# A change to a kernel

A Trainium2 kernel in Tile. Each change is traced through the code before it is run; then its result is given, and at the end why.

## The inputs

From the reference program:

~~~python
D_MODEL = 1024
BATCH = 1
SEQ = 1024
DEPTH = 1
MEM_LEN = 256
N_MIXERS = 4
GROUP_WIDTH = D_MODEL // N_MIXERS
DIL_HEADS = 4
DIL_HEAD_DIM = GROUP_WIDTH // DIL_HEADS
DIL_BRANCHES = ((128, 1), (512, 4), (2048, 16))
ATTN_BLOCK = 128
RET_HEADS = 4
RET_DK = GROUP_WIDTH // RET_HEADS
RET_DV = GROUP_WIDTH // RET_HEADS
RET_CHUNK = 128
GLA_HEADS = 4
GLA_DV = GROUP_WIDTH // GLA_HEADS
GLA_DK = GLA_DV // 2
GLA_GATE_RANK = 16
GLA_TAU = 16.0
GLA_CHUNK = 64
S5_CH = 16
S5_GROUPS = GROUP_WIDTH // S5_CH
S5_STATE = 64
S5_DT_MIN = 1e-3
S5_DT_MAX = 1e-1
MEM_HEADS = 4
MEM_HEAD_DIM = D_MODEL // MEM_HEADS
D_FF = (8 * D_MODEL + 767) // 768 * 256
DEEPNORM_ALPHA = (2 * DEPTH) ** 0.25
DEEPNORM_BETA = (8 * DEPTH) ** -0.25
LN_EPS = 1e-5
NEG_INF = -1e30
D_IN = sum(IN_SIZES)
kernel_name = 'hybrid_dilated_ret_gla_s5_block'
_first_inputs = setup_inputs
_narrow_inputs = setup_inputs
~~~

The reference program's inputs, by name, type and shape:

~~~text
x: float32 [1, 1024, 1024]
mem: float32 [1, 256, 1024]
w_in: float32 [1, 1024, 2832]
ret_gn_g: float32 [1, 256]
gla_w_gate: float32 [1, 16, 128]
gla_b_gate: float32 [1, 128]
gla_gn_g: float32 [1, 256]
s5_a_re: float32 [1, 16, 64]
s5_a_im: float32 [1, 16, 64]
s5_log_dt: float32 [1, 16]
s5_b_re: float32 [1, 16, 64, 16]
s5_b_im: float32 [1, 16, 64, 16]
s5_c_re: float32 [1, 16, 16, 64]
s5_c_im: float32 [1, 16, 16, 64]
s5_d: float32 [1, 16, 16]
s5_w_glu: float32 [1, 256, 256]
s5_b_glu: float32 [1, 256]
w_mix_out: float32 [1, 1024, 1024]
ln_mix_g: float32 [1, 1024]
ln_mix_b: float32 [1, 1024]
w_mem_q: float32 [1, 1024, 1024]
w_mem_kv: float32 [1, 1024, 2048]
w_mem_o: float32 [1, 1024, 1024]
ln_mem_g: float32 [1, 1024]
ln_mem_b: float32 [1, 1024]
w_ff_gate: float32 [1, 1024, 2816]
w_ff_up: float32 [1, 1024, 2816]
w_ff_down: float32 [1, 2816, 1024]
ln_ff_g: float32 [1, 1024]
ln_ff_b: float32 [1, 1024]
~~~

## The kernel

This version passes the check below. Parts that the changes do not touch are left out, as marked.

~~~python
import math
from contextlib import ExitStack
import numpy as np
import concourse.bass as bass
import concourse.tile as tile
from concourse import mybir
F32 = mybir.dt.float32
F32R = mybir.dt.float32r
I32 = mybir.dt.int32
U8 = mybir.dt.uint8
BF16 = mybir.dt.bfloat16
AF = mybir.ActivationFunctionType
ALU = mybir.AluOpType
PSUM = bass.MemoryType.PSUM
P = 128
S = 1024
NT = S // P
D = 1024
KC = D // P
DFF = 2816
NFF = DFF // P
ALPHA = 2.0 ** 0.25
EPS = 1e-5
WCH = 1024
C4 = 37
NPAIR = NFF // 2
NFIRST = 3
HV = ("A11", "A12", "A22", "S1", "S2", "S3", "S4")
SUW = 1024 + 3 * P
class Kernel:
    def __init__(self, ctx, tc, a):
        self.tc, self.nc, self.a, self.es = tc, tc.nc, a, ctx
        self.c4 = ctx.enter_context(tc.tile_pool(name="c4", bufs=C4))
        self.cst = ctx.enter_context(tc.tile_pool(name="cst", bufs=1))
        self.sp = ctx.enter_context(tc.tile_pool(name="sp", bufs=4))
        self.wp = ctx.enter_context(tc.tile_pool(name="wp", bufs=1))
        self.psx = ctx.enter_context(ExitStack())
        self.ps = self.psx.enter_context(tc.tile_pool(name="ps", bufs=2, space=PSUM))
        dr = ctx.enter_context(tc.tile_pool(name="ydr", bufs=1, space=bass.MemoryType.DRAM))
        self.ydr = [dr.tile([P, 1024], F32, tag=f"ydr{k}", name=f"ydr{k}") for k in range(9)]
        self.sur = [dr.tile([P, SUW], F32, tag=f"sur{k}", name=f"sur{k}") for k in range(2)]
        dt = lambda n, w: dr.tile([P, w], F32, tag=n, name=n)
# ... lines 43 to 55 left out
    def pin(self, i):
        if self.pinned and self.pe is not None:
            self.order(i, self.pe)
        self.pe = i
        return i
    def mm(self, *a, **k):
        return self.pin(self.nc.tensor.matmul(*a, **k))
    def tp(self, out, in_):
        return self.pin(self.nc.tensor.transpose(out, in_, self.ident))
    def bank(self, s, n=512):
        return self.ps.tile([P, n], F32, tag="ps", name=self.nm(s))
    def tr(self, s):
        return self.ps.tile([P, 4, P], F32, tag="tr", name=self.nm(s))
    def two(self, s):
        return self.ps.tile([P, 1024], F32, tag="pd", name=self.nm(s))
    def next_w(self, ahead=3):
        while self.wq and len(self.wi) <= ahead:
            self.wi.append(self.loadw(*self.wq.pop(0)))
        return self.wi.pop(0)
    def item(self, name, gen, srcs):
        self.items.append((name, gen, srcs))
        self.wq += [q if isinstance(q, tuple) else (q,) for q in srcs]
    def fill(self, limit):
        while True:
            if self.fg is None:
                if self.fi > limit:
                    return None
                self.fg = self.items[self.fi][1]
            try:
                return next(self.fg)
            except StopIteration:
                self.fg = None
                self.fi += 1
    def weave(self, mixer, limit, rate=1.0):
        at = {it[0]: i for i, it in enumerate(self.items)}
# ... lines 91 to 104 left out
    def nm(self, s):
        self.n += 1
        return f"{s}{self.n}"
    def const(self, name, shape, dt=F32, pool=None):
        t = (pool or self.cst).tile(shape, dt, tag=name, name=self.nm(name))
        self.nc.sync.dma_start(t, self.a[name])
        return t
    def big(self, s, dt=F32):
        t = self.c4.tile([P, 1024], dt, tag="c4", name=self.nm(s))
        i = self.nc.gpsimd.memset(t[:, 0:2].bitcast(F32), 0.0)
        if self.touch is not None:
            self.order(i, self.touch)
        self.touch = i
        return t
    def half(self, s, dt=F32):
        return self.sp.tile([P, 512], dt, tag="t2", name=self.nm(s))
    def small(self, s, shape, dt=F32, bufs=4):
        return self.sp.tile(shape, dt, tag=s, name=self.nm(s), bufs=bufs)
    def split(self, hi, lo, src):
        return (self.nc.scalar.copy(out=hi, in_=src),
                self.nc.vector.tensor_tensor(out=lo, in0=src, in1=hi.bitcast(F32), op=ALU.subtract))
    def split_all(self, parts):
        for hi, lo, src in parts:
            self.nc.scalar.copy(out=hi, in_=src)
        for hi, lo, src in parts:
            self.last = self.nc.vector.tensor_tensor(out=lo, in0=src, in1=hi.bitcast(F32), op=ALU.subtract)
    def loadw(self, src, n=1024):
        raw = self.wp.tile([P, WCH], F32, tag="wraw", name=self.nm("wraw"), bufs=3)
        load = self.nc.sync.dma_start(raw[:, :n], src)
        hi = self.wp.tile([P, WCH], F32R, tag="whi", name=self.nm("whi"), bufs=4)
        lo = self.wp.tile([P, WCH], F32R, tag="wlo", name=self.nm("wlo"), bufs=4)
        self.last_load = (load, *self.split(hi[:, :n], lo[:, :n], raw[:, :n]))
        return hi[:, :n], lo[:, :n]
    def gate(self, ins, anchor):
        self.tc.add_manual_dep(ins.ins, anchor.ins.name, mybir.DependencyInfo(
            mybir.DependencyClass.Sync, mybir.DependencyReason.DATA), reason="late")
        return ins
    def order(self, ins, before):
        self.tc.add_manual_dep(ins.ins, before.ins.name, mybir.DependencyInfo(
            mybir.DependencyClass.NoSync, mybir.DependencyReason.DATA), reason="order")
        return ins
    def mm3(self, out, l, r, start, stop, **k):
        mm = self.mm
        mm(out, l[0], r[0], start=start, stop=False, **k)
        mm(out, l[0], r[1], start=False, stop=False, **k)
        mm(out, l[1], r[0], start=False, stop=stop, **k)
    def copy(self, out, in_):
        self.alt ^= 1
        if self.alt:
            return self.nc.scalar.copy(out=out, in_=in_)
        return self.nc.vector.tensor_copy(out, in_)
# ... lines 156 to 183 left out
    def bcast_row(self, name):
        t = self.big(name)
        self.gate(self.nc.sync.dma_start(t, self.a[name]), self.last)
        return t
    def residual(self, x, sl, i, ps, scale):
        if i == 0:
            self.acc[id(x)] = self.small("lnacc", [P, 8], bufs=9)
        a = self.acc[id(x)]
        return self.nc.vector.scalar_tensor_tensor(out=x[:, sl], in0=x[:, sl], scalar=scale, in1=ps, op0=ALU.mult,
                                                   op1=ALU.add, accum_out=a[:, i:i + 1])
    def layer_norm(self, x, g, b, n):
        nc = self.nc
        m = self.small("lnm", [P, 1])
        nc.vector.tensor_reduce(out=m, in_=self.acc.pop(id(x))[:, :n], axis=mybir.AxisListType.X, op=ALU.add)
        nc.vector.tensor_scalar(out=m, in0=m, scalar1=-1.0 / D, scalar2=None, op0=ALU.mult)
        sq = self.half("sq").bitcast(BF16)
        v = self.small("lnv", [P, 1])
        nc.scalar.activation(out=sq, in_=x, func=AF.Square, bias=m, scale=1.0, accum_out=v)
        nc.vector.tensor_scalar(out=v, in0=v, scalar1=1.0 / D, scalar2=EPS, op0=ALU.mult, op1=ALU.add)
        rs = self.rsqrt(v, 1, "ln")
        nc.vector.scalar_tensor_tensor(out=x, in0=x, scalar=m, in1=g, op0=ALU.add, op1=ALU.mult)
        nc.vector.scalar_tensor_tensor(out=x, in0=x, scalar=rs, in1=b, op0=ALU.mult, op1=ALU.add)
# ... lines 206 to 232 left out
    def transpose_x(self, x, dst, tt):
        c0 = (tt % 4) * P
        for q in range(2):
            ps = self.tr("xt")
            for k in range(4):
                kk = 4 * q + k
                self.tp(ps[:, k, :], x[:, kk * P:(kk + 1) * P])
            self.split_all([[d[2 * q + kp].rearrange("p (k t) -> p k t", k=2)[:, :, c0:c0 + P] for d in dst]
                            + [ps[:, 2 * kp:2 * kp + 2, :]] for kp in range(2)])
    def new_xT(self, s, ks=range(4)):
        return [{k: self.big(s, F32R) for k in ks} for _ in range(2)]
    @staticmethod
    def kT(xT, k):
        return [x[k // 2][:, (k % 2) * 512:(k % 2) * 512 + 512] for x in xT]
    def mem_load(self):
        m = [[], []]
        for i in range(2):
            raw = self.wp.tile([P, WCH], F32, tag="wraw", name=self.nm("wraw"), bufs=3)
            self.gate(self.nc.sync.dma_start(raw[:, :1024], self.a["memT"][i]), self.last)
            hi, lo = self.big("memh", F32R), self.big("meml", F32R)
            self.split(hi, lo, raw[:, :1024])
            m[0].append(hi)
            m[1].append(lo)
        self.memT = m
# ... lines 257 to 281 left out
    def load_y(self, k):
        raw = self.big("yraw")
        self.gate(self.nc.sync.dma_start(raw, self.ydr[k]), self.late)
        return raw
    def mix_pre(self, hf, anchor):
        raw = [self.big("yraw") for _ in range(2)]
        for k in range(4, 8):
            self.gate(self.nc.sync.dma_start(raw[k // 2 - 2][:, (k % 2) * 512:(k % 2) * 512 + 512],
                                             self.ydr[k][:, hf * 512:(hf + 1) * 512]), anchor)
        self.yT.append(self.new_xT("yT", (2, 3)))
        for k in range(2):
            self.split(self.yT[hf][0][2 + k], self.yT[hf][1][2 + k], raw[k])
    def y_lhs(self, k, tt):
        return [x[:, (tt % 4) * P:(tt % 4 + 1) * P] for x in self.kT(self.yT[tt // 4], k)]
    def mix_part(self, tt, c, w, ks, scale, acc):
        ps = self.bank("mx")
        for k in ks:
# ... lines 299 to 309 left out
    def fill_mixcd(self):
        self.X = []
        for tt in range(NT):
            self.X.append(self.big("X"))
            self.gate(self.nc.sync.dma_start(self.X[tt], self.a["x"][tt]), self.last)
        for c in range(2):
            w = [self.next_w() for _ in range(2)]
            for tt in range(NT):
                yield from self.mix_part(tt, c, w, range(4, 8), ALPHA, False)
# ... lines 319 to 342 left out
    def fill_q(self, hf, h):
        xT = self.x1T[hf]
        q = self.t[f"q{hf}{h}"] = [self.big("q", F32R) for _ in range(2)]
        ps = self.two("q")
        for f in range(2):
            w = self.next_w()
            for k in range(KC):
                self.mm3(ps[:, f * 512:(f + 1) * 512], [x[:, k * P:(k + 1) * P] for x in w], self.kT(xT, k),
                         k == 0, k == KC - 1)
                if f == 1 and k == KC - 1:
                    self.split_all([[x[:, c:c + 512] for x in (*q, ps)] for c in (0, 512)])
                yield 0.65
# ... lines 355 to 357 left out
        ps = [pp[t // 2][:, t % 2, :] for t in range(4)]
# ... lines 359 to 375 left out
    def mem_turn(self, pm):
        pT = [self.big("pT", F32R) for _ in range(2)]
        ps = [self.tr("pt") for _ in range(2)]
        for mt in range(2):
            for t in range(4):
                self.tp(ps[mt][:, t, :], pm[:, t, mt * P:(mt + 1) * P])
        for mt in range(2):
            sl = slice(mt * 512, (mt + 1) * 512)
            self.split(pT[0][:, sl], pT[1][:, sl], ps[mt].rearrange("p a b -> p (a b)"))
        return pT
    def mem_pv(self, pT, h):
        o = [self.big("oT", F32R) for _ in range(2)]
        ps = self.two("pv")
        ps = [ps[:, :512], ps[:, 512:]]
        for dt in range(2):
            for mt in range(2):
                c = h * 256 + dt * P
                self.mm3(ps[dt], [self.V[i][mt][:, c:c + P] for i in range(2)],
                         [x[:, mt * 512:(mt + 1) * 512] for x in pT], mt == 0, mt == 1)
        self.split_all([[x[:, dt * 512:(dt + 1) * 512] for x in o] + [ps[dt]] for dt in range(2)])
        return o
    def mem_heads(self, hf):
# ... lines 398 to 401 left out
        yield f"q{hf}1"
        def scores(h):
            pm[h] = self.mem_scores(self.t.pop(f"q{hf}{h}"), h)
        scores(0)
        yield 6.0
        pT = self.mem_turn(pm.pop(0))
# ... lines 408 to 412 left out
        pT = self.mem_turn(pm.pop(1))
# ... lines 414 to 417 left out
        pT = self.mem_turn(pm.pop(2))
# ... lines 419 to 424 left out
        w, ps = [self.next_w() for _ in range(4)], self.two("wo")
# ... lines 426 to 429 left out
        pT = self.mem_turn(pm.pop(3))
# ... lines 431 to 436 left out
    def xt_new(self, hf):
        if hf:
            self.x1T[1] = self.new_xT("xT")
        else:
            self.xr, self.xv = {}, {}
    def xt(self, t):
        if self.xr is None:
            self.transpose_x(self.X[t], self.x1T[t // 4], t)
        else:
            self.x2_turn(t)
    def x2_turn(self, t):
        th, c0 = t // 4, (t % 4) * P
# ... lines 449 to 460 left out
    def x2_version(self, name, src):
        v = self.xv[name] = [[self.big("xv", F32R) for _ in range(2)] for _ in range(2)]
        for kp in range(2):
            self.split(v[0][kp], v[1][kp], src[kp])
# ... lines 465 to 479 left out
    def o_part(self, ps, oT, w, t, ks):
        for k in ks:
            lhs = [oT[i][k // 2][:, (k % 2) * 512 + t * P:(k % 2) * 512 + t * P + P] for i in range(2)]
            r = [x[:, (k % 2) * 512:(k % 2) * 512 + 512] for x in w[k // 2]]
            self.mm3(ps[:, t * 512:(t + 1) * 512], lhs, r, k == 0, k == KC - 1)
# ... lines 485 to 525 left out
        for hf in range(2):
# ... lines 527 to 535 left out
    def down_sums(self, i):
        nc = self.nc
        raw = [self.big("dw") for _ in range(2)]
        for r, f in zip(raw, (i, i + NPAIR)):
            nc.sync.dma_start(r, self.a["w_down"][f])
        (b11, b12), (b21, b22) = [(q[:, :512], q[:, 512:]) for q in raw]
        for n, o, x, y in (("T1", b11, b12, b11), ("T3", b12, b22, b12), ("T2", b22, b22, b11), ("T4", b21, b21, b22)):
            nc.gpsimd.tensor_tensor(out=o, in0=x, in1=y, op=ALU.subtract)
            nc.sync.dma_start(self.tdr[i][n], o)
    def versions(self, *raws):
        hi = self.wp.tile([P, WCH], F32R, tag="whi", name=self.nm("whi"), bufs=4)
        lo = self.wp.tile([P, WCH], F32R, tag="wlo", name=self.nm("wlo"), bufs=4)
        for c, raw in zip((0, 512), raws) if len(raws) > 1 else ((0, raws[0]),):
            n = raw.shape[-1]
            self.split(hi[:, c:c + n], lo[:, c:c + n], raw)
        return hi, lo
    def gu_stream(self):
        nc, g = self.nc, self.nc.gpsimd
        wt = lambda: self.wp.tile([P, WCH], F32, tag="wraw", name=self.nm("wraw"), bufs=3)
        def load(t, i, q):
            nc.sync.dma_start(t, self.a["w_gu"][i, q])
            return t
        def sub(o, x, y, op=ALU.subtract):
            g.tensor_tensor(out=o, in0=x, in1=y, op=op)
# ... lines 560 to 582 left out
    def more_v(self, n):
        while len(self.vi) < n:
            v = next(self.vs, None)
            if v is None:
                break
            self.vi.append(v)
    def next_v(self, ahead=2):
        self.more_v(ahead + 1)
        return self.vi.pop(0)
    def gu_prod(self, ps, name, start):
        w, x = self.next_v(), self.xv[name]
        for m in range(2):
            for k in range(4):
                c = m * 512 + k * P
                self.mm3(ps[m], [q[:, c:c + P] for q in w], [q[k // 2][:, (k % 2) * 512:(k % 2) * 512 + 512] for q in x],
                         start and k == 0, k == 3, skip_group_check=True)
            yield m
# ... lines 600 to 612 left out
    def gu_rest(self, i, e1, h):
# ... lines 614 to 616 left out
        H = lambda t, m: t[:, m * 512:m * 512 + 512]
        tt = lambda e, o, x, y, op=ALU.add: e.tensor_tensor(out=o, in0=x, in1=y, op=op)
        def finish(t, m, src):
            tt(v, H(t, m), src[m], H(t, m))
            if m == 0:
                nc.scalar.activation(out=H(t, 0), in_=H(t, 0), func=AF.Silu)
            else:
                tt(v, H(t, 0), H(t, 0), H(t, 1), ALU.mult)
# ... lines 625 to 634 left out
        st = lambda n, t: nc.sync.dma_start(d[n], t)
# ... lines 636 to 649 left out
    def down_raw(self, i, an, bn):
        nc, r = self.nc, self.wp.tile([P, WCH], F32, tag="wraw", name=self.nm("wraw"), bufs=3)
        nc.sync.dma_start(r[:, :512], self.hdr[i][an])
        b = self.tdr[i][bn] if bn[0] == "T" else self.a["w_down"][i + (bn[1] == "2") * NPAIR][
            :, (bn[2] == "2") * 512:(bn[2] == "2") * 512 + 512]
        nc.sync.dma_start(r[:, 512:], b)
        return r
    def down_stream(self, names):
        for an, bn in names:
            for i in range(NPAIR):
                yield self.versions(self.down_raw(i, an, bn))
    def ffn(self, out):
# ... lines 662 to 664 left out
        self.ps = self.psx.enter_context(self.tc.tile_pool(name="pf", bufs=8, space=PSUM, reuse_waits="tile"))
        self.bank = lambda s: self.ps.tile([P, 512], F32, tag="b", name=self.nm(s))
# ... lines 667 to 670 left out
        def mid():
            self.xt(7)
            self.g0 = [self.big(n) for n in ("gr", "gr", "gs", "gs")]
            self.x2_sums()
# ... lines 675 to 684 left out
        def more_x(ts):
            for t in ts:
                self.X.append(self.big("X"))
                nc.sync.dma_start(self.X[t], self.xdr[t])
# ... lines 689 to 693 left out
        def keep(i):
            raw = self.down_raw(i, "A22", "T4")
            kept.append([self.big("dv", F32R) for _ in range(2)])
            self.split(*kept[-1], raw)
        def add(x, sl, ps, scale):
            nc.vector.scalar_tensor_tensor(out=x[:, sl], in0=x[:, sl], scalar=scale, in1=ps, op0=ALU.mult, op1=ALU.add)
        def product(ps, start, evict, ahead=()):
            for i in range(NPAIR):
                w = self.next_v()
                if i in ahead:
                    keep(len(kept))
                for j in range(4):
                    self.mm3(ps[j], [q[:, j * P:(j + 1) * P] for q in w], [q[:, 512:] for q in w],
                             start and i == 0, i == NPAIR - 1, skip_group_check=True)
                    if i == NPAIR - 1:
                        evict(j, ps[j])
        def low(j, ps):
            self.residual(X[j], hs[1], 1, ps, 1.0)
            self.last_norm(j, g, b, out, hs)
        def high(j, ps):
            self.residual(X[4 + j], hs[1], 0, ps, 1.0)
            add(X[4 + j], hs[0], ps, ALPHA)
        r, ac = [[self.bank(n) for _ in range(4)] for n in ("dr", "da")]
        product(r, True, lambda j, ps: add(X[j], hs[0], ps, ALPHA))
        product(ac, True, lambda j, ps: self.residual(X[j], hs[0], 0, ps, 1.0))
        more_x(range(4, 8))
        product(ac, False, lambda j, ps: add(X[j], hs[1], ps, ALPHA), (1, 4, 7, 10))
        r = [self.bank("dr") for _ in range(4)]
        product(r, True, lambda j, ps: add(X[4 + j], hs[1], ps, ALPHA), (1, 4, 7, 10))
        product(r, False, low, (2, 5, 8))
        product(ac, False, high)
        for j in range(4):
            ps = self.bank("dn")
# ... lines 727 to 730 left out
    def load_xk(self, k, eng):
# ... lines 732 to 734 left out
        for hf in range(2):
            sl = slice(hf * 512, (hf + 1) * 512)
            i = (eng.dma_start(raw[:, sl], self.a["xT"][k][:, sl]), nc.scalar.copy(out=self.xh[k][:, sl], in_=raw[:, sl]),
                 nc.vector.tensor_tensor(
                     out=self.xl[k][:, sl], in0=raw[:, sl], in1=self.xh[k][:, sl].bitcast(F32), op=ALU.subtract))
# ... lines 740 to 744 left out
    def chain(self, ins):
        if self.prev is not None:
            for i, e in zip(ins, self.prev):
                self.order(i, e)
        self.prev = ins
    def xm(self, k, sl):
        return [self.xh[k][:, sl], self.xl[k][:, sl]]
    def proj_first(self):
        self.xh, self.xl = [None] * KC, [None] * KC
        self.prev, self.w0 = None, []
        self.pinned = True
        acc = [self.two("p0"), self.two("p0"), [self.bank("p0"), self.bank("p0")]]
        acc = [[a[:, :512], a[:, 512:]] for a in acc[:2]] + acc[2:]
        warm = self.tr("warm").rearrange("p a b -> p (a b)")
        for _ in range(4):
            self.mm(warm[:, :256], self.zero[:, :P], self.zero[:, :256], start=True, stop=True)
        w0 = self.a["w_p0"]
        self.wq += [(w0[0][:, :384], 384), (w0[0][:, 384:], 384)] + [(w0[kp], 768) for kp in range(1, 4)]
# ... lines 763 to 774 left out
                for f in range(3):
                    for hf in range(2):
                        c = (k % 2 * 384 if k >= 2 else 0) + f * P
                        self.mm3(acc[f][hf], [x[:, c:c + P] for x in w],
                                 self.xm(k, slice(hf * 512, (hf + 1) * 512)), k == 0, k == KC - 1)
            self.s5_setup()
        self.su = []
        for f in range(2):
            t = self.big("su")
            for hf in range(2):
                o = t.rearrange("p (s c) -> p s c", c=P)[:, :, hf * 64:(hf + 1) * 64]
                self.nc.scalar.copy(out=o, in_=acc[f][hf].rearrange("p (c s) -> p s c", s=8))
            self.su.append(t)
            self.nc.sync.dma_start(self.sur[f][:, 3 * P:], t)
        t = self.big("gq")
        for hf in range(2):
            self.last = self.nc.scalar.copy(out=t[:, hf * 512:(hf + 1) * 512], in_=acc[2][hf])
        self.nc.sync.dma_start(self.ydr[8], t)
    def ev_q(self, name):
        t = [None, None]
        self.t[name] = t
        def evac(hf, ps):
            if hf == 0:
                t[:] = [self.big("q", F32R) for _ in range(2)]
            sl, r = slice(hf * 512, (hf + 1) * 512), [slice(0, 64), slice(64, 128)]
            self.split_all([[t[h][r[h], sl], t[h][r[1 - h], sl], ps[r[h]]] for h in range(2)])
        return evac
    def ev_k(self, name):
        res = [None, None, None]
        self.t[name] = res
        def evac(hf, ps):
            if hf == 0:
                for h in range(3):
                    res[h] = self.big("k", F32R)
            sl = slice(hf * 512, (hf + 1) * 512)
            r = [slice(0, 64), slice(64, 128)]
            for h in range(2):
                self.nc.scalar.copy(out=res[h][r[1 - h], sl], in_=ps[r[h]])
            self.split_all([[res[h][r[h], sl], res[2][r[h], sl], ps[r[h]]] for h in range(2)])
        return evac
    def ev_fm(self, name, i):
        def evac(hf, ps):
            if hf == 0:
                self.t.setdefault(name, {})[i] = self.big(name)
            self.last = self.copy(self.t[name][i][:, hf * 512:(hf + 1) * 512], ps)
        return evac
    def fill_fm(self, evacs, pre=None):
        if pre:
            pre()
        for evac in evacs:
            w = self.next_w()
            for hf in range(2):
                ps = self.bank("fm")
                for k in range(KC):
                    self.mm3(ps, [x[:, k * P:(k + 1) * P] for x in w], self.xm(k, slice(hf * 512, (hf + 1) * 512)),
                             k == 0, k == KC - 1)
                    if k == KC - 1:
                        evac(hf, ps)
                    yield 0.65
    def fill_v(self, name, n):
        c = 4 if n == 256 else 3
        w = [self.next_w() for _ in range(-(-KC // c))]
        out = []
        for tt in range(NT):
            if tt % 4 == 0:
                out.append(self.pre.pop(0) if self.pre else self.big(name))
            ps = self.bank(name, n)
            for k in range(KC):
                self.mm3(ps, self.xm(k, slice(tt * P, (tt + 1) * P)),
                         [x[:, (k % c) * n:(k % c + 1) * n] for x in w[k // c]], k == 0, k == KC - 1)
                if k == KC - 1:
                    o = out[tt // 4][:, (tt % 4) * 256:(tt % 4 + 1) * 256]
                    if n > 256:
                        self.last = self.nc.scalar.copy(out=o, in_=ps[:, :256])
                        self.nc.scalar.copy(out=self.glow[:, tt, :], in_=ps[:, 256:])
                    else:
                        self.last = self.centred(o, ps)
                    self.t[name] = [out[q // 4][:, (q % 4) * 256:(q % 4 + 1) * 256] for q in range(tt + 1)]
                yield 0.34
    def centred(self, out, src):
        nc = self.nc
        m = self.small("vm", [P, 4])
        g = lambda q: q.rearrange("p (h e) -> p h e", h=4)
        nc.vector.tensor_reduce(out=m, in_=g(src), axis=mybir.AxisListType.X, op=ALU.add)
        nc.vector.tensor_scalar(out=m, in0=m, scalar1=-1.0 / 64, scalar2=None, op0=ALU.mult)
        return nc.vector.tensor_tensor(out=g(out), in0=g(src), in1=m.unsqueeze(2).to_broadcast([P, 4, 64]), op=ALU.add)
    def dilated(self, f):
        nc = self.nc
        yield from ("dv", f"q{f}", f"k{f}")
        q, k, v = self.t[f"q{f}"], self.t[f"k{f}"], self.t["dv"]
        Z = []
        for h in range(2):
            z = self.big("Z")
            nc.sync.dma_start(z, self.a["dil_bias"][2 * f + h])
            Z.append(z)
        pb, tb = [self.big("dp") for _ in range(2)], [self.big("dpT") for _ in range(3)]
        y = self.big("ya")
        st, l, o, rl = {}, {}, {}, {}
        def scores(j):
            i, h = j // 2, j % 2
            n = (i + 1) * P
            if h == 0:
                l[i] = self.small("dl", [P, 2])
            s = st[j] = self.two("ds")
            for c0 in range(0, n, 512):
                c1 = min(n, c0 + 512)
                r, qt = slice(64 * h, 64 * h + 64), slice(i * P, (i + 1) * P)
                self.mm(s[:, c0:c1], q[h][:, qt], k[h][:, c0:c1], start=True, stop=False)
                self.mm(s[:, c0:c1], q[h][r, qt], k[2][r, c0:c1], start=False, stop=True)
            p = pb[j % 2]
            m = self.small("dm", [P, 1])
            nc.vector.tensor_tensor_reduce(out=p[:, :n], in0=s[:, :n], in1=Z[h][:, 1024 - n:],
                                           scale=0.125, scalar=-3e38, op0=ALU.add, op1=ALU.max, accum_out=m)
            nc.vector.tensor_scalar(out=m, in0=m, scalar1=-1.0, scalar2=None, op0=ALU.mult)
            nc.scalar.activation(out=p[:, :n], in_=p[:, :n], func=AF.Exp, bias=m, scale=1.0,
                                 accum_out=l[i][:, h:h + 1])
        def turn(j):
            i = j // 2
            p, pT, t = pb[j % 2], tb[j % 3], st.pop(j)
            for b in range(i + 1):
                self.tp(t[:, b * P:(b + 1) * P], p[:, b * P:(b + 1) * P])
            n = (i + 1) * P
            for c0 in range(0, n, 512):
                c1 = min(n, c0 + 512)
                self.copy(pT[:, c0:c1], t[:, c0:c1])
        def values(i):
            if i % 4 == 0:
                o[i // 4], rl[i // 4] = self.tr("do"), self.half("drl")
            for b in range(i + 1):
                for h in range(2):
                    hh = 2 * f + h
                    self.mm(o[i // 4][64 * h:64 * h + 64, i % 4, :], v[b][:, hh * 64:(hh + 1) * 64],
                            tb[(2 * i + h) % 3][:, b * P:(b + 1) * P], start=b == 0, stop=b == i, tile_position=(0, 64 * h))
            nc.vector.reciprocal(out=l[i], in_=l[i])
            nc.vector.tensor_copy(rl[i // 4][:, (i % 4) * P:(i % 4 + 1) * P].rearrange("p (h e) -> p h e", h=2),
                                  l[i].unsqueeze(2).to_broadcast([P, 2, 64]))
        def back(q):
            t, r = self.tr("dy"), self.half("dr")
            for i in range(4):
                self.tp(t[:, i, :], rl[q][:, i * P:(i + 1) * P])
            flat = lambda x: x.rearrange("p a b -> p (a b)")
            nc.scalar.copy(out=r, in_=flat(t))
            nc.vector.tensor_tensor(out=y[:, q * 512:(q + 1) * 512], in0=flat(o[q]), in1=r, op=ALU.mult)
        scores(0)
        scores(1)
        yield 4.45
        for j in range(17):
            if j < 16:
                turn(j)
            if j and j % 2 == 0:
                values(j // 2 - 1)
            if j == 8 or j == 16:
                back(j // 8 - 1)
            yield 1.9
            if j + 2 < 16:
                scores(j + 2)
        self.spill(f, [y])
    def silu_gate(self, g, gn):
        nc = self.nc
        for f in range(2):
            for hf in range(2):
                x = g[f][:, hf * 512:(hf + 1) * 512]
                t = self.half("gate")
                nc.scalar.activation(out=t, in_=x, func=AF.Tanh, scale=0.5)
                nc.vector.scalar_tensor_tensor(out=x, in0=t, scalar=1.0, in1=x, op0=ALU.add, op1=ALU.mult)
                nc.vector.tensor_scalar(out=x, in0=x, scalar1=gn[:, f:f + 1], scalar2=0.5, op0=ALU.mult, op1=ALU.mult)
        return g
    def head_turn(self, s):
        x = self.half("oT").rearrange("p (z a n) -> p z a n", z=2, a=2)[:, 0]
        self.nc.scalar.copy(out=x, in_=s[:, :, 256:384])
        return x
    def head_part(self, tt, oT, view, xo):
        nc = self.nc
        src = self.tr("ob")[:, :2, :]
        for a in range(2):
            self.tp(src[:, a, :], oT[:, a, :])
        if tt % 4 == 0:
            xo[tt // 4] = self.big("ho"), self.small("hnv", [P, 16])
            self.hsq = self.big("hsq")
        x, v = xo[tt // 4]
        sl = slice((tt % 4) * 256, (tt % 4 + 1) * 256)
        last = nc.scalar.copy(out=view(x[:, sl]), in_=src)
        sq = self.hsq[:, sl]
        nc.scalar.activation(out=view(sq), in_=src, func=AF.Square)
        nc.vector.tensor_reduce(out=v[:, (tt % 4) * 4:(tt % 4) * 4 + 4], in_=sq.rearrange("p (g e) -> p g e", e=64),
                                axis=mybir.AxisListType.X, op=ALU.add)
        return last
    def head_norm(self, x, v, scale=None):
        nc = self.nc
        x3 = x.rearrange("p (g e) -> p g e", e=64)
        b16 = lambda q: q.unsqueeze(2).to_broadcast([P, 16, 64])
        g4 = lambda q: q.rearrange("p (t h) -> p t h", h=4)
        s4 = lambda q: q.unsqueeze(1).to_broadcast([P, 4, 4])
        if scale is not None:
            nc.vector.tensor_tensor(out=g4(v), in0=g4(v), in1=s4(scale[1]), op=ALU.mult)
        nc.vector.tensor_scalar(out=v, in0=v, scalar1=1.0 / 64, scalar2=EPS, op0=ALU.mult, op1=ALU.add)
        rs = self.rsqrt(v, 16, "hn")
        if scale is not None:
            nc.vector.tensor_tensor(out=g4(rs), in0=g4(rs), in1=s4(scale[0]), op=ALU.mult)
        return nc.vector.tensor_tensor(out=x3, in0=x3, in1=b16(rs), op=ALU.mult)
    def head_out(self, x, gate, y, hf):
        sl = slice(hf * 512, (hf + 1) * 512)
        for f in range(2):
            t = self.tr("hy")
            for i in range(4):
                c = i * 256 + f * P
                self.tp(t[:, i, :], x[:, c:c + P])
            i = self.nc.vector.tensor_tensor(out=y[f][:, sl], in0=t.rearrange("p a b -> p (a b)"), in1=gate[f][:, sl],
                                             op=ALU.mult)
        return i
    def retention(self):
# ... lines 986 to 991 left out
        R = self.big("R")
        self.gate(nc.gpsimd.memset(R[:, :128], 0.0), self.last)
        kdt = [self.big("kdt") for _ in range(2)]
        yield 2.5
        U = self.two("rU")
        def keys(tt):
            t = self.tr("rk")
            for f in range(2):
                self.tp(t[:, f, :], k[f][:, tt * P:(tt + 1) * P])
            nc.vector.tensor_tensor(out=kdt[tt // 4][:, (tt % 4) * 256:(tt % 4 + 1) * 256].rearrange("p (h d) -> p h d", h=4),
                                    in0=t[:, :2, :].rearrange("p a (b d) -> p (a b) d", b=2),
                                    in1=kd.unsqueeze(2).to_broadcast([P, 4, 64]), op=ALU.mult)
        keys(0)
        yield 1.0
        for tt in range(NT - 1):
# ... lines 1007 to 1009 left out
            for h in range(4):
                c = tt * P + (h // 2) * 64
                self.mm(U[64 * (h % 2):64 * (h % 2) + 64, c:c + 64], o[:, h * 64:(h + 1) * 64],
                        v[tt][:, h * 64:(h + 1) * 64], start=True, stop=True)
            yield 0.7
        for tt in range(NT - 1):
# ... lines 1016 to 1026 left out
        y = [self.big("yb") for _ in range(2)]
        st, xo = {}, {}
        def scores(tt):
            sl = slice(tt * P, (tt + 1) * P)
            s = self.two("rs").rearrange("p (a n) -> p a n", a=2)
            for h in range(4):
                r = slice(64 * (h % 2), 64 * (h % 2) + 64)
                c = (h // 2) * P
                self.mm(s[:, h % 2, c:c + P], k[h // 2][r, sl], q[h // 2][r, sl], start=True, stop=True)
            w = self.half("rw")
            nc.vector.tensor_tensor(out=w.rearrange("p (a n) -> p a n", a=2), in0=s[:, :, :256],
                                    in1=dec[:, :512].rearrange("p (a n) -> p a n", a=2), op=ALU.mult)
            st[tt] = s, w
        def values(tt):
            sl = slice(tt * P, (tt + 1) * P)
            s, w = st.pop(tt)
            for i in range(2 if tt else 1):
                for h in range(4):
                    a, j = h % 2, h // 2
                    r, c = slice(64 * a, 64 * a + 64), (a * 2 + j) * P
                    o, z = s[64 * j:64 * j + 64, a, 256:384], tt * P + j * 64
                    if i:
                        self.mm(o, R[r, z:z + 64], q[j][r, sl], start=False, stop=True, tile_position=(64 * a, 64 * j))
                    else:
                        self.mm(o, v[tt][:, h * 64:(h + 1) * 64], w[:, c:c + P], start=True, stop=tt == 0,
                                tile_position=(0, 64 * j))
            st[tt] = self.head_turn(s)
        def back(tt):
            self.late = self.head_part(tt, st.pop(tt), lambda o: o.rearrange("p (j a e) -> p a j e", j=2, a=2), xo)
            if tt % 4 == 3:
                return self.head_norm(*xo[tt // 4], sc)
# ... lines 1058 to 1075 left out
    def gla(self):
# ... lines 1077 to 1134 left out
        U = self.two("gU")
        R = self.big("gR")
# ... lines 1137 to 1155 left out
        st, xo = {}, {}
        def scores(tt):
            sl = slice(tt * P, (tt + 1) * P)
            s = self.two("gs").rearrange("p (a n) -> p a n", a=2)
            for h in range(4):
                r = slice(64 * (h // 2), 64 * (h // 2) + 64)
                self.mm(s[:, h // 2, (h % 2) * P:(h % 2 + 1) * P], ke[r, sl], qi[h % 2][r, sl], start=True, stop=True)
            w = att[:, (tt % 2) * 512:(tt % 2) * 512 + 512]
            nc.vector.copy_predicated(out=w.rearrange("p (a n) -> p a n", a=2),
                                      mask=self.gla_mask.rearrange("p (a n) -> p a n", a=2), data=s[:, :, :256])
            st[tt] = s, w
        def values(tt):
            s, w = st.pop(tt)
            for h in range(4):
                a, j = h // 2, h % 2
                self.mm(s[64 * j:64 * j + 64, a, 256:384], v[tt][:, h * 64:(h + 1) * 64], w[:, h * P:(h + 1) * P],
                        start=True, stop=False, tile_position=(0, 64 * j))
            for e in range(2):
                for h in range(4):
                    a, j = h // 2, h % 2
                    r, c = slice(64 * a, 64 * a + 64), (2 * tt + e) * 64
                    self.mm(s[64 * j:64 * j + 64, a, 256 + 64 * e:320 + 64 * e], R[r, c:c + 64], qi[j][r, c:c + 64],
                            start=False, stop=e == 1, tile_position=(64 * a, 64 * j))
            st[tt] = self.head_turn(s)
        def back(tt):
            self.head_part(tt, st.pop(tt), lambda o: o.rearrange("p (a c) -> p a c", a=2), xo)
            if tt % 4 == 3:
                self.head_norm(*xo[tt // 4])
# ... lines 1184 to 1200 left out
    def exp_precise(self, x, n, s):
# ... lines 1202 to 1205 left out
        M = 12582912.0
# ... lines 1207 to 1233 left out
    def s5_setup(self):
# ... lines 1235 to 1237 left out
        def t(q, *sh):
            if q in keep:
                return self.small("s5" + q, [P] + list(sh), bufs=1)
            if len(sh) == 1:
                return self.cv(sh[0])
            return self.cv(sh[0] * sh[1]).rearrange("p (a b) -> p a b", b=sh[1])
        are, aim, dt = self.s5a[:, 0:8], self.s5a[:, 8:16], t("dt", 8)
        M = 12582912.0
# ... lines 1246 to 1251 left out
        c1 = 6.28125
# ... lines 1253 to 1300 left out
        c0 = self.big("s5k")
        self.s5k = [c0[:, 512 + 256 * i:768 + 256 * i] for i in range(2)]
        c0 = [c0[:, 256 * i:256 * i + 256].rearrange("p (a b) -> p a b", b=32) for i in range(2)]
# ... lines 1304 to 1336 left out
    def s5_tables(self, h):
# ... lines 1338 to 1362 left out
        K = self.s5k[h]
        v.tensor_copy(K, kp[:, :2, :].rearrange("p a b -> p (a b)"))
        self.s5t.append((Vw, K.rearrange("p (b a c) -> p a b c", a=4, b=2), Cp))
    def s5_rot(self, h):
        r3 = lambda q: q.rearrange("p (j c) -> p j c", c=P)
        rot, ph = self.big("s5rot"), self.big("s5ph")
        bc = lambda q: self.s5[q][:, 4 * h:4 * h + 4].unsqueeze(2).to_broadcast([P, 4, P])
        m8 = self.s5m[:, :P].unsqueeze(1).to_broadcast([P, 4, P])
        sn, cs = r3(rot[:, :512]), r3(rot[:, 512:])
        self.sincos(r3(ph[:, :512]), m8, bc("fh"), bc("fl"), sn, cs)
        return sn, cs
    def s5_delays(self, h, D):
        for jj in range(4):
            t = self.sur[h]
            for p in range(4):
                src = bass.AP(t.tensor, t.offset + 32 * jj * SUW + P * p, [[SUW, 32], [1, 1024]])
                self.nc.sync.dma_start(D[jj][32 * p:32 * p + 32], src)
# ... lines 1380 to 1391 left out
        zr, zi, ta, tb = r3(z[:, :512]), r3(z[:, 512:]), r3(zz[:, :512]), r3(zz[:, 512:])
        tt = lambda o, a, b, op: v.tensor_tensor(out=o, in0=a, in1=b, op=op)
        sr, si = r3(s[:, :512]), r3(s[:, 512:])
        def scan(o, x):
            for jj in range(4):
                r8 = self.s5["r8"][:, 4 * h + jj:4 * h + jj + 1].to_broadcast([P, P])
                v.tensor_tensor_scan(out=o[:, jj, :], data0=r8, data1=x[:, jj, :], initial=0.0,
                                     op0=ALU.mult, op1=ALU.add)
# ... lines 1400 to 1418 left out
    def s5_inner(self, K, D):
        yp = self.two("sy").rearrange("p (q a b) -> p q a b", q=2, b=P)
        for tq in range(2):
            for dd in range(tq + 1):
                for jj in range(4):
                    a = 4 * (tq - dd)
                    self.mm(yp[32 * jj:32 * jj + 32, tq], K[:, jj, dd, :], D[jj][:, a:a + 4, :],
                            start=dd == 0, stop=False, tile_position=(0, 32 * jj))
        return yp
    def s5_outer(self, h, yp, Cp, X):
# ... lines 1429 to 1432 left out
        for tq in range(2):
            for t in range(4):
                for i in range(2):
                    for jj in range(4):
                        self.mm(yp[32 * jj:32 * jj + 32, tq, t, :], C4[i][:, jj, 4 * tq + t, :], X[i][:, jj, :],
                                start=False, stop=i == 1 and t == 3, tile_position=(0, 32 * jj))
        for tq in range(2):
            sl = slice(tq * 512, (tq + 1) * 512)
# ... lines 1441 to 1445 left out
            tt(u, u, yv, ALU.mult)
            nc.scalar.activation(out=u, in_=u, func=AF.Tanh, scale=0.7978845608028654)
            v.scalar_tensor_tensor(out=su[:, sl], in0=u, scalar=1.0, in1=yv, op0=ALU.add, op1=ALU.mult)
    def s5_glu(self, D):
        nc, v, g2 = self.nc, self.nc.vector, self.su
        y = D[0:2]
        for f in range(2):
            gq = D[2 + f]
            v.tensor_scalar(out=gq, in0=g2[f], scalar1=0.25, scalar2=None, op0=ALU.mult)
            ps = self.two("glu")
            for tq in range(2):
                sl = slice(tq * 512, (tq + 1) * 512)
                for k in range(2):
                    self.mm(ps[:, sl], self.wglu[:, k, f * P:(f + 1) * P], g2[k][:, sl], start=k == 0, stop=k == 1)
            for tq in range(2):
                sl = slice(tq * 512, (tq + 1) * 512)
                th = self.half("s5t")
                nc.scalar.activation(out=th, in_=ps[:, sl], func=AF.Tanh, bias=self.bglu[:, f:f + 1], scale=0.25)
                v.scalar_tensor_tensor(out=y[f].rearrange("p (c t) -> p t c", t=8)[:, 4 * tq:4 * tq + 4, :],
                                       in0=th.rearrange("p (t c) -> p t c", c=P), scalar=1.0,
                                       in1=gq[:, sl].rearrange("p (t c) -> p t c", c=P), op0=ALU.add, op1=ALU.mult)
        self.spill(6, y)
    def s5_start(self):
        nc = self.nc
        W = [self.s5_powers(self.s5["bb"], 0, 4 * h, False, [self.big("s5W") for _ in range(2)], nc.vector)
             for h in range(2)]
        C = [self.s5_powers(self.s5["c"], 8, 4 * h, True, [self.big("s5C") for _ in range(2)], nc.vector)
             for h in range(2)]
        self.s5w, self.s5t = list(zip(W, C)), []
        self.s5r = self.s5_rot(0)
        self.s5D = [self.big("s5D") for _ in range(4)]
        self.s5d3 = [d.rearrange("p (s c) -> p s c", c=P) for d in self.s5D]
    def s5_run(self):
        D = self.s5d3
# ... lines 1480 to 1498 left out
    def consts(self):
        nc = self.nc
        self.halfpi = self.small("halfpi", [P, 1], bufs=1)
        nc.vector.memset(self.halfpi, math.pi / 2)
        self.s5a = self.const("s5a", [P, 24])
# ... lines 1504 to 1511 left out
    def consts_late(self):
# ... lines 1513 to 1515 left out
        self.s5d, self.gn_ret, self.gn_gla, self.gla_b = s[:, 0:2], s[:, 4:6], s[:, 6:8], s[:, 8:9]
        self.bglu = self.small("bglu", [P, 2], bufs=1)
        nc.vector.tensor_scalar(out=self.bglu, in0=s[:, 2:4], scalar1=0.5, scalar2=None, op0=ALU.mult)
        self.wglu = self.const("w_glu", [P, 2, 256])
# ... lines 1520 to 1522 left out
        self.gla_mask = self.cst.tile([P, 512], U8, tag="gmask", name="gmask")
        nc.vector.tensor_copy(self.gla_mask, m)
        self.glow = self.cst.tile([P, NT, 16], F32, tag="glow", name="glow")
    def cv(self, n):
        if self.carve[1] + n > 1024:
            self.carve = [self.big("s5c"), 0]
        o = self.carve[1]
        self.carve[1] += n
        return self.carve[0][:, o:o + n]
    def spill(self, k, y):
        for i, t in enumerate(y):
            self.nc.sync.dma_start(self.ydr[k + i], t)
    def items_all(self):
        a = self.a
        dv = [(a["w_dv"][i][:, :min(3, KC - 3 * i) * 272], min(3, KC - 3 * i) * 272) for i in range(3)]
        fm = lambda *ix: [a["w_fm"][i] for i in ix]
        self.item("dv", self.fill_v("dv", 272), dv)
        for f in range(2):
            self.item(f"q{f}", self.fill_fm([self.ev_q(f"q{f}")]), fm(2 * f))
            self.item(f"k{f}", self.fill_fm([self.ev_k(f"k{f}")]), fm(2 * f + 1))
        self.item("gk", self.fill_fm([self.ev_fm("gk", 0)]), fm(12))
        self.item("gv", self.fill_v("gv", 256), [a["w_gv"][i] for i in range(2)])
        self.item("gog", self.fill_fm([self.ev_fm("gog", i) for i in range(2)]), fm(4, 5))
        self.item("rk", self.fill_fm([self.ev_fm("rk", i) for i in range(2)]), fm(8, 9))
        self.item("rv", self.fill_v("rv", 256), [a["w_rv"][i] for i in range(2)])
        self.item("rq", self.fill_fm([self.ev_fm("rq", i) for i in range(2)]), fm(6, 7))
        self.item("rg", self.fill_fm([self.ev_fm("rg", i) for i in range(2)], self.mem_load), fm(10, 11))
        self.item("kv", self.fill_kv(), [a["w_kT"][f] for f in range(8)]
                  + [a["w_v"][c, p] for c in range(2) for p in range(4)])
        self.item("cd", self.fill_mixcd(), [a["w_mix"][1, c, i] for c in range(2) for i in range(2)])
        self.item("ab", self.fill_mixab(), [a["w_mix"][0, c, i] for c in range(2) for i in range(2)])
    def run(self, out, only_front=False):
        self.proj_first()
        self.pre = [self.big("dv") for _ in range(2)]
        self.s5_start()
        self.items_all()
        self.weave(self.s5_run(), "k0")
        self.weave(self.dilated(0), "gv")
# ... lines 1561 to 1569 left out
        self.ffn(out)
def chunks_k(w, c0, n, ks):
    return np.concatenate([w[k * P:(k + 1) * P, c0:c0 + n] for k in ks], axis=1)
def tables():
    f = {}
# ... lines 1575 to 1594 left out
def host(i):
# ... lines 1596 to 1633 left out
    f.update(tables())
    st = lambda q: q.reshape(8, 2, 64, -1).transpose(1, 2, 0, 3).reshape(P, -1)
    are, aim, ldt, br, bi, cr, ci = [np.asarray(i["s5_" + n])[0] for n in
                                     ("a_re", "a_im", "log_dt", "b_re", "b_im", "c_re", "c_im")]
    f["s5a"] = np.concatenate([st(are), st(aim), st(np.repeat(ldt[:, None], 64, axis=1))], axis=1)
    f["s5bc"] = np.concatenate([st(br), st(bi), st(cr.transpose(0, 2, 1)), st(ci.transpose(0, 2, 1))], axis=1)
    col = lambda n: np.asarray(i[n])[0].reshape(-1, P).T
    f["smallv"] = np.concatenate([col(n) for n in ("s5_d", "s5_b_glu", "ret_gn_g", "gla_gn_g", "gla_b_gate")], axis=1)
# ... lines 1642 to 1644 left out
def kernel(**inputs):
    import concourse.bacc as bacc
    from concourse.bass_utils import run_bass_kernel_spmd
    nc = bacc.Bacc("TRN2", target_bir_lowering=False, num_devices=1)
    arrays = host(inputs)
    a = {k: nc.dram_tensor("in_" + k, v.shape, mybir.dt.from_np(v.dtype), kind="ExternalInput").ap()
         for k, v in arrays.items()}
    out = nc.dram_tensor("out", (NT, P, D), F32, kind="ExternalOutput").ap()
    with tile.TileContext(nc, schedule_with_timeline_sim=True) as tc, ExitStack() as ctx:
        Kernel(ctx, tc, a).run(out)
    r = run_bass_kernel_spmd(nc, [{"in_" + k: v for k, v in arrays.items()}], core_ids=[0])
    return np.asarray(r.results[0]["out"]).reshape(1, S, D)
~~~

## The check

Each version is built for the chip and then run in the instruction-level simulator with its race detector on. The run must end, and the outputs must be finite and agree with the reference within bounds. A version can fail by a data race, a semaphore race, a deadlock, NaN or inf, wrong values, a read of memory that it has not written, or a refusal by the build. The simulator fills memory that was never written with NaN and refuses most reads of bytes that still belong to an earlier tile. Tile gives a tile its slot at its first write; tiles of one tag take their slots in the order in which the code first writes them, while other ready work may be reordered; a deadlock over slots is found when the kernel is built.

## Change 1, to the kernel above

~~~diff
--- before.py
+++ after.py
@@ -790,27 +790,14 @@
         for hf in range(2):
             self.last = self.nc.scalar.copy(out=t[:, hf * 512:(hf + 1) * 512], in_=acc[2][hf])
         self.nc.sync.dma_start(self.ydr[8], t)
-    def ev_q(self, name):
-        t = [None, None]
+    def ev_hl(self, name):
+        t = []
         self.t[name] = t
         def evac(hf, ps):
             if hf == 0:
-                t[:] = [self.big("q", F32R) for _ in range(2)]
-            sl, r = slice(hf * 512, (hf + 1) * 512), [slice(0, 64), slice(64, 128)]
-            self.split_all([[t[h][r[h], sl], t[h][r[1 - h], sl], ps[r[h]]] for h in range(2)])
-        return evac
-    def ev_k(self, name):
-        res = [None, None, None]
-        self.t[name] = res
-        def evac(hf, ps):
-            if hf == 0:
-                for h in range(3):
-                    res[h] = self.big("k", F32R)
+                t.extend(self.big(name[0], F32R) for _ in range(2))
             sl = slice(hf * 512, (hf + 1) * 512)
-            r = [slice(0, 64), slice(64, 128)]
-            for h in range(2):
-                self.nc.scalar.copy(out=res[h][r[1 - h], sl], in_=ps[r[h]])
-            self.split_all([[res[h][r[h], sl], res[2][r[h], sl], ps[r[h]]] for h in range(2)])
+            self.split_all([[t[0][:, sl], t[1][:, sl], ps]])
         return evac
     def ev_fm(self, name, i):
         def evac(hf, ps):
@@ -867,30 +854,31 @@
             z = self.big("Z")
             nc.sync.dma_start(z, self.a["dil_bias"][2 * f + h])
             Z.append(z)
-        pb, tb = [self.big("dp") for _ in range(2)], [self.big("dpT") for _ in range(3)]
+        pb, tb = [self.big("dp") for _ in range(2)], [self.big("dpT") for _ in range(2)]
         y = self.big("ya")
         st, l, o, rl = {}, {}, {}, {}
-        def scores(j):
-            i, h = j // 2, j % 2
-            n = (i + 1) * P
-            if h == 0:
-                l[i] = self.small("dl", [P, 2])
-            s = st[j] = self.two("ds")
+        def scores(i):
+            n, qt = (i + 1) * P, slice(i * P, (i + 1) * P)
+            l[i] = self.small("dl", [P, 2])
+            for h in range(2):
+                st[2 * i + h] = self.two("ds")
             for c0 in range(0, n, 512):
                 c1 = min(n, c0 + 512)
-                r, qt = slice(64 * h, 64 * h + 64), slice(i * P, (i + 1) * P)
-                self.mm(s[:, c0:c1], q[h][:, qt], k[h][:, c0:c1], start=True, stop=False)
-                self.mm(s[:, c0:c1], q[h][r, qt], k[2][r, c0:c1], start=False, stop=True)
-            p = pb[j % 2]
-            m = self.small("dm", [P, 1])
-            nc.vector.tensor_tensor_reduce(out=p[:, :n], in0=s[:, :n], in1=Z[h][:, 1024 - n:],
-                                           scale=0.125, scalar=-3e38, op0=ALU.add, op1=ALU.max, accum_out=m)
-            nc.vector.tensor_scalar(out=m, in0=m, scalar1=-1.0, scalar2=None, op0=ALU.mult)
-            nc.scalar.activation(out=p[:, :n], in_=p[:, :n], func=AF.Exp, bias=m, scale=1.0,
-                                 accum_out=l[i][:, h:h + 1])
+                for a, b in ((0, 0), (1, 0), (0, 1)):
+                    for h in range(2):
+                        r = slice(64 * h, 64 * h + 64)
+                        self.mm(st[2 * i + h][:, c0:c1], q[a][r, qt], k[b][r, c0:c1], start=a + b == 0, stop=b == 1)
+            for h in range(2):
+                s, p = st[2 * i + h], pb[h]
+                m = self.small("dm", [P, 1])
+                nc.vector.tensor_tensor_reduce(out=p[:, :n], in0=s[:, :n], in1=Z[h][:, 1024 - n:],
+                                               scale=0.125, scalar=-3e38, op0=ALU.add, op1=ALU.max, accum_out=m)
+                nc.vector.tensor_scalar(out=m, in0=m, scalar1=-1.0, scalar2=None, op0=ALU.mult)
+                nc.scalar.activation(out=p[:, :n], in_=p[:, :n], func=AF.Exp, bias=m, scale=1.0,
+                                     accum_out=l[i][:, h:h + 1])
         def turn(j):
             i = j // 2
-            p, pT, t = pb[j % 2], tb[j % 3], st.pop(j)
+            p, pT, t = pb[j % 2], tb[j % 2], st.pop(j)
             for b in range(i + 1):
                 self.tp(t[:, b * P:(b + 1) * P], p[:, b * P:(b + 1) * P])
             n = (i + 1) * P
@@ -904,7 +892,7 @@
                 for h in range(2):
                     hh = 2 * f + h
                     self.mm(o[i // 4][64 * h:64 * h + 64, i % 4, :], v[b][:, hh * 64:(hh + 1) * 64],
-                            tb[(2 * i + h) % 3][:, b * P:(b + 1) * P], start=b == 0, stop=b == i, tile_position=(0, 64 * h))
+                            tb[h][:, b * P:(b + 1) * P], start=b == 0, stop=b == i, tile_position=(0, 64 * h))
             nc.vector.reciprocal(out=l[i], in_=l[i])
             nc.vector.tensor_copy(rl[i // 4][:, (i % 4) * P:(i % 4 + 1) * P].rearrange("p (h e) -> p h e", h=2),
                                   l[i].unsqueeze(2).to_broadcast([P, 2, 64]))
@@ -916,18 +904,17 @@
             nc.scalar.copy(out=r, in_=flat(t))
             nc.vector.tensor_tensor(out=y[:, q * 512:(q + 1) * 512], in0=flat(o[q]), in1=r, op=ALU.mult)
         scores(0)
-        scores(1)
         yield 4.45
-        for j in range(17):
-            if j < 16:
-                turn(j)
-            if j and j % 2 == 0:
-                values(j // 2 - 1)
-            if j == 8 or j == 16:
-                back(j // 8 - 1)
-            yield 1.9
-            if j + 2 < 16:
-                scores(j + 2)
+        for i in range(8):
+            turn(2 * i)
+            turn(2 * i + 1)
+            yield 1.6
+            values(i)
+            if i % 4 == 3:
+                back(i // 4)
+            if i < 7:
+                scores(i + 1)
+                yield 2.3
         self.spill(f, [y])
     def silu_gate(self, g, gn):
         nc = self.nc
@@ -1538,8 +1525,8 @@
         fm = lambda *ix: [a["w_fm"][i] for i in ix]
         self.item("dv", self.fill_v("dv", 272), dv)
         for f in range(2):
-            self.item(f"q{f}", self.fill_fm([self.ev_q(f"q{f}")]), fm(2 * f))
-            self.item(f"k{f}", self.fill_fm([self.ev_k(f"k{f}")]), fm(2 * f + 1))
+            self.item(f"q{f}", self.fill_fm([self.ev_hl(f"q{f}")]), fm(2 * f))
+            self.item(f"k{f}", self.fill_fm([self.ev_hl(f"k{f}")]), fm(2 * f + 1))
         self.item("gk", self.fill_fm([self.ev_fm("gk", 0)]), fm(12))
         self.item("gv", self.fill_v("gv", 256), [a["w_gv"][i] for i in range(2)])
         self.item("gog", self.fill_fm([self.ev_fm("gog", i) for i in range(2)]), fm(4, 5))
~~~

### Trace

1. The diff, hunk by hunk.
 - Hunk 1 replaces `ev_q` and `ev_k` with `ev_hl`. It takes two `c4` tiles per name, writes full-partition hi and lo, and stores them in `self.t[name]`.
 - Hunk 2 changes `tb` from 3 to 2 `c4` tiles. `scores` now covers both heads of row block `i`, taking two `pd` PSUM tiles and using 64-row matmuls. `turn` indexes `tb[j % 2]`.
 - Hunk 3: `values` indexes `tb[h]`.
 - Hunk 4: the loop goes from 17 half steps to 8 steps, with new yields.
 - Hunk 5: `items_all` calls `ev_hl` for `q{f}` and `k{f}`.

2. `ev_hl` contents. The evac at hf=0 runs `t.extend(self.big(name[0], F32R) for _ in range(2))`, so `t` holds two [128,1024] tiles. `self.split_all([[t[0][:, sl], t[1][:, sl], ps]])` writes columns 0:512 at hf=0 and 512:1024 at hf=1, on all 128 partitions. `ps` is the `ps`-tag bank [128,512], so shapes match. ScalarE copies from PSUM to SBUF, then VectorE subtracts with one PSUM input and one SBUF input. The Trainium skill's PSUM page allows a VectorE instruction only one PSUM tensor input, and that is what this has. Both halves of both tiles are written, and the `big` memset covers only two columns that are then overwritten.

3. Is the list filled before `dilated` reads it? `q, k, v = self.t[f"q{f}"], self.t[f"k{f}"], self.t["dv"]` follows `yield from ("dv", f"q{f}", f"k{f}")`. `self.t[name] = t` is set at `items_all`, and `extend` mutates the same list object. The names `q{f}` and `k{f}` are the ones hunk 5 passes; by the order of the `split_all` arguments, index 0 is hi and index 1 is lo. How `weave` serves a name is left out; the protocol itself is unchanged.

4. Do the products still add up? Formerly head h had `q[h]` with hi rows `r[h]` and lo rows on the other half, times `k[h]` with hi on both halves: hi·hi + lo·hi. Then `k[2]` added hi·lo.
 Now `(a, b)` takes (0,0), (1,0), (0,1): `q[0]·k[0]`, `q[1]·k[0]`, `q[0]·k[1]` over rows `r`. These are hi·hi, lo·hi and hi·lo, the same three terms. Head h lives on partitions 64h to 64h+63 in both operands: the old evac read `ps[r[h]]` for it, and the new one keeps it in place. Values agree up to summation order.

5. Accumulation flags. `start=a + b == 0` is true only at (0,0), and `stop=b == 1` only at (0,1). For i=0, n=128, one c0: six matmuls, h alternating. For i=4, n=640: c0=0 with c1=512, then c0=512 with c1=640. For i=7, n=1024: two full 512 chunks. Each chunk is one 2 KiB bank of the `pd` tile, so each bank sees exactly one start, then two adds.
 Could one head's start clear the other's bits? The zero region is the bank holding the output; `st[2i]` and `st[2i+1]` are separate `pd` tiles of 4 KiB, two banks each, so no bank is shared.

6. Row tiles. Head 0 matmuls use array rows 0-63, and head 1 rows 64-127, alternately issued, so they may run together. The skill's PSUM page says that different row tiles must not access one PSUM bank at the same time. For i=7, c0=0: head 0 writes the first bank of one `pd` slot, head 1 the first bank of the other. Within a bank all three matmuls use the same rows. The later `self.tp(t[:, b * P:(b + 1) * P], ...)` into that tile uses all rows, but it reads `p`, which comes after the reduce that read the finished scores. Fill matmuls go to `ps`-tag banks. No bank meets two row tiles at once.

7. Operand legality. `q[a][r, qt]` is [64,128] and `k[b][r, c0:c1]` is [64, up to 512], both F32R, starting at partition 0 or 64 alike. Output is 128 partitions from 0. Starts are at quadrant boundaries, so the row position follows from the operands.

8. PSUM slots for `pd`, bufs=2. `scores(0)` takes slots 0 and 1. `turn(0)` and `turn(1)` pop them, transpose into them and copy out; nothing reads them afterwards. `scores(1)` then takes both again. At i=3 the sequence is turn(6), turn(7), values(3), back(0), scores(4). Does `scores(i+1)` wait on anything traced after it? Its slots need only the copies of turn(2i) and turn(2i+1), all earlier.
 At `yield 2.3` both slots are held: could a filling item want `pd` there? The printed fills of `dv`, `q`, `k`, `gk`, `gv` use `self.bank`. Both slots were also held at the old `yield 4.45`. `fill_kv` is left out, and so is the limit given to `dilated(1)`; nothing printed puts a `pd` fill in that window.

9. `pb` and `tb` reuse. `pb[h]` is written by scores(i+1) after turn(2i+h) read it, an anti-dependence on the same tile that Tile orders. `tb[h]` is written by turn(2i+h), read by values(i) as `tb[h]`, and rewritten at turn(2i+2+h), traced after values(i). With j%2 = h always, index and content match: i=0 tb 0,1; i=4 j=8,9 gives 0,1; i=7 j=14,15 gives 0,1. The third buffer was needed when turn(2i+2) preceded values(i); that order has gone.

10. Small tiles. `l[i]` is taken in scores(i) and last used in values(i), with at most one live across a step, against bufs=4. Both columns are written, by `accum_out=l[i][:, h:h + 1]` for h=0,1, before `nc.vector.reciprocal`. `dm` takes one per head, bufs=4. `o` and `rl` appear at values(0) and values(4), as before, and `back` runs at i=3 and i=7, once all four column blocks are written. `scores(8)` is never called, because of `if i < 7`.

11. `c4` slots. Per f, `k` goes from 3 to 2 and `dpT` from 3 to 2; `q` stays at 2. Demand on the 37 slots falls. Yield sums go from 4.45 + 17·1.9 = 36.75 to 4.45 + 8·1.6 + 7·2.3 = 33.35, so filling runs slightly less far ahead during this mixer. Could that shift make a later cycle over slots? `weave`, `gla` and part of `retention` are left out, so this cannot be counted fully. The printed change lessens pressure.

12. Names and scopes. No printed line still refers to `ev_q` or `ev_k`. The loop variable `a` in `scores` is local and does not touch `self.a`; `i` in the generator is not captured, since each helper takes its own argument.

13. Weighing. No printed line yields a fault. The riskiest new access is the pair of 64-row matmul chains running side by side; `st[2 * i + h] = self.two("ds")` closes it by giving each head its own banks. Some doubt remains over the unprinted pacing of `weave`. The forecast is that this version passes.

Verdict before the run: it passes the check (chance of passing: 88 in 100).

### Result

The version passed the check.

## Why change 1 passed

A near version deadlocked:

~~~text
DeadlockException: Deadlock detected!
Tile k216_1770 (needed by I-1771, InstMemset from kernel.py::114) is waiting for a slot of tag 'c4' of pool 'c4' (bufs=37); all of that tag's slots are held by Z174_1564, Z175_1567, dp176_1570, dp177_1572, dpT178_1574, dpT179_1576, dpT180_1578, dv66_626, dv67_628, k163_1491, k164_1493, k165_1495, k166_1497, k213_1764, k214_1766, k215_1768, q147_1250, q148_1252, q191_1630, q192_1632, xh15_245, xh26_312, xh38_360, xh41_390, xh44_420, xh52_463, xh55_493, xh9_227, xl10_229, xl16_247, xl27_314, xl39_362, xl42_392, xl45_422, xl53_465, xl56_495, ya181_1580.
[cut]
~~~

From that version to this one (the hunks that bear on the fault; 2 others are left out):

~~~diff
--- before.py
+++ after.py
@@ -791,27 +791,12 @@
             self.last = self.nc.scalar.copy(out=t[:, hf * 512:(hf + 1) * 512], in_=acc[2][hf])
         self.nc.sync.dma_start(self.ydr[8], t)
-    def ev_q(self, name):
-        t = [None, None]
+    def ev_hl(self, name):
+        t = []
         self.t[name] = t
         def evac(hf, ps):
             if hf == 0:
-                t[:] = [self.big("q", F32R) for _ in range(2)]
-            sl, r = slice(hf * 512, (hf + 1) * 512), [slice(0, 64), slice(64, 128)]
-            self.split_all([[t[h][r[h], sl], t[h][r[1 - h], sl], ps[r[h]]] for h in range(2)])
-        return evac
-    def ev_k(self, name):
-        res = [None] * 4
-        self.t[name] = res
-        def evac(hf, ps):
-            if hf == 0:
-                for h in range(4):
-                    res[h] = self.big("k", F32R)
-                for h in range(2):
-                    self.nc.gpsimd.memset(res[2 + h][64 - 64 * h:128 - 64 * h].bitcast(F32), 0.0)
+                t.extend(self.big(name[0], F32R) for _ in range(2))
             sl = slice(hf * 512, (hf + 1) * 512)
-            r = [slice(0, 64), slice(64, 128)]
-            for h in range(2):
-                self.nc.scalar.copy(out=res[h][r[1 - h], sl], in_=ps[r[h]])
-            self.split_all([[res[h][r[h], sl], res[2 + h][r[h], sl], ps[r[h]]] for h in range(2)])
+            self.split_all([[t[0][:, sl], t[1][:, sl], ps]])
         return evac
     def ev_fm(self, name, i):
@@ -870,28 +855,29 @@
             nc.sync.dma_start(z, self.a["dil_bias"][2 * f + h])
             Z.append(z)
-        pb, tb = [self.big("dp") for _ in range(2)], [self.big("dpT") for _ in range(3)]
+        pb, tb = [self.big("dp") for _ in range(2)], [self.big("dpT") for _ in range(2)]
         y = self.big("ya")
         st, l, o, rl = {}, {}, {}, {}
-        def scores(j):
-            i, h = j // 2, j % 2
-            n = (i + 1) * P
-            if h == 0:
-                l[i] = self.small("dl", [P, 2])
-            s = st[j] = self.two("ds")
+        def scores(i):
+            n, qt = (i + 1) * P, slice(i * P, (i + 1) * P)
+            l[i] = self.small("dl", [P, 2])
+            for h in range(2):
+                st[2 * i + h] = self.two("ds")
             for c0 in range(0, n, 512):
                 c1 = min(n, c0 + 512)
-                qt = slice(i * P, (i + 1) * P)
-                self.mm(s[:, c0:c1], q[h][:, qt], k[h][:, c0:c1], start=True, stop=False)
-                self.mm(s[:, c0:c1], q[h][:, qt], k[2 + h][:, c0:c1], start=False, stop=True)
-            p = pb[j % 2]
-            m = self.small("dm", [P, 1])
-            nc.vector.tensor_tensor_reduce(out=p[:, :n], in0=s[:, :n], in1=Z[h][:, 1024 - n:],
-                                           scale=0.125, scalar=-3e38, op0=ALU.add, op1=ALU.max, accum_out=m)
-            nc.vector.tensor_scalar(out=m, in0=m, scalar1=-1.0, scalar2=None, op0=ALU.mult)
-            nc.scalar.activation(out=p[:, :n], in_=p[:, :n], func=AF.Exp, bias=m, scale=1.0,
-                                 accum_out=l[i][:, h:h + 1])
+                for a, b in ((0, 0), (1, 0), (0, 1)):
+                    for h in range(2):
+                        r = slice(64 * h, 64 * h + 64)
+                        self.mm(st[2 * i + h][:, c0:c1], q[a][r, qt], k[b][r, c0:c1], start=a + b == 0, stop=b == 1)
+            for h in range(2):
+                s, p = st[2 * i + h], pb[h]
+                m = self.small("dm", [P, 1])
+                nc.vector.tensor_tensor_reduce(out=p[:, :n], in0=s[:, :n], in1=Z[h][:, 1024 - n:],
+                                               scale=0.125, scalar=-3e38, op0=ALU.add, op1=ALU.max, accum_out=m)
+                nc.vector.tensor_scalar(out=m, in0=m, scalar1=-1.0, scalar2=None, op0=ALU.mult)
+                nc.scalar.activation(out=p[:, :n], in_=p[:, :n], func=AF.Exp, bias=m, scale=1.0,
+                                     accum_out=l[i][:, h:h + 1])
         def turn(j):
             i = j // 2
-            p, pT, t = pb[j % 2], tb[j % 3], st.pop(j)
+            p, pT, t = pb[j % 2], tb[j % 2], st.pop(j)
             for b in range(i + 1):
                 self.tp(t[:, b * P:(b + 1) * P], p[:, b * P:(b + 1) * P])
@@ -919,16 +905,15 @@
             nc.vector.tensor_tensor(out=y[:, q * 512:(q + 1) * 512], in0=flat(o[q]), in1=r, op=ALU.mult)
         scores(0)
-        scores(1)
         yield 4.45
-        for j in range(17):
-            if j < 16:
-                turn(j)
-            if j and j % 2 == 0:
-                values(j // 2 - 1)
-            if j == 8 or j == 16:
-                back(j // 8 - 1)
-            yield 1.9
-            if j + 2 < 16:
-                scores(j + 2)
+        for i in range(8):
+            turn(2 * i)
+            turn(2 * i + 1)
+            yield 1.6
+            values(i)
+            if i % 4 == 3:
+                back(i // 4)
+            if i < 7:
+                scores(i + 1)
+                yield 2.3
         self.spill(f, [y])
     def silu_gate(self, g, gn):
~~~

The tightest resource is the `c4` tag, `bufs=37`. In the near version `ev_k` takes four tiles per name (`res = [None] * 4`) and `dilated` three `dpT`.

The message's holders are two `Z`, two `dp`, three `dpT`, two `dv`, four `k` of the first pair, three `k` of the second, four `q`, eight `xh`, eight `xl` and one `ya`: 37. The waiter is `k216_1770`, the fourth `k` of the second pair, at its `InstMemset`. It needs a 38th slot while the mixer still holds its own. Rule, from the message: when all of its tag's slots are held, a tile gets no slot until one of the holders is released.

Here `t.extend(self.big(name[0], F32R) for _ in range(2))` gives each `k` two tiles, and `tb` has two. The same set then counts 33 with both `k` pairs complete, leaving four spare. The kernel before the change, with three `k` tiles, counts 36.

Two `k` tiles suffice because hi and lo keep each head on its own partitions, and `q[a][r, qt]` with `k[b][r, c0:c1]` forms all three products. Two `dpT` suffice because the new loop calls `values(i)` before the next `turn`. The two heads' row tiles write separate `pd` tiles, which meets the skill's PSUM rule on row tiles and banks. Behaviour on a chip: not run.

The trace in hindsight. The forecast was right. Step 11 decided it: `k` from 3 to 2 and `dpT` from 3 to 2 lower the demand on 37 slots. It stopped short of a count; the message's list allows one, 33 for the same set. Step 11's remark on how far filling runs ahead rests on the unprinted `weave`, and step 8's on `pd` during `dilated(1)` rests on the unprinted limit and `fill_kv`; the pass settles both as no deadlock in this build. Step 13 ranked the paired 64-row chains as riskiest, closed by separate `pd` tiles; the near run, which has no such chains, failed over `c4` slots instead.

To carry over. When a change alters how many tiles of a shared tag an evacuation or mixer takes, add up every tile live at the moment the next item's tiles are first written, while the running mixer holds its own, against the tag's `bufs`.
